# A change to a kernel

A Trainium2 kernel in raw Bass. Each change is traced through the code before it is run; then its result is given, and at the end why.

## The inputs

From the reference program:

~~~python
D_MODEL = 1024
BATCH = 1
SEQ = 512
DEPTH = 2
CONV_WIDTH = 512
CONV_KSIZE = 3
ATTN_HEADS = 8
HEAD_DIM = 64
ATTN_WIDTH = ATTN_HEADS * HEAD_DIM
IDX_HEADS = 8
IDX_DIM = 64
INDEX_TOPK = 256
Q_BLOCK = 128
ROPE_THETA = 10000.0
POOL_WINDOWS = (2, 4, 8, 16)
POOL_GROUPS = 4
POOL_WIDTH = 512
POOL_GROUP_DIM = POOL_WIDTH // POOL_GROUPS
N_BRANCHES = 3
RMS_EPS = 1e-6
IN_SPLITS = (CONV_WIDTH, CONV_WIDTH, CONV_WIDTH, CONV_WIDTH,
             ATTN_WIDTH, ATTN_WIDTH, ATTN_WIDTH, ATTN_WIDTH,
             IDX_HEADS * IDX_DIM, IDX_DIM, IDX_HEADS,
             POOL_WIDTH, POOL_WIDTH,
             N_BRANCHES * D_MODEL)
IN_WIDTH = 4 * CONV_WIDTH + 4 * ATTN_WIDTH + IDX_HEADS * IDX_DIM + IDX_DIM + IDX_HEADS + 2 * POOL_WIDTH + N_BRANCHES * D_MODEL
GRID_W = 64
ATT_Q_HEADS = 8
ATT_KV_HEADS = 2
ATT_Q_W = ATT_Q_HEADS * HEAD_DIM
ATT_KV_W = ATT_KV_HEADS * HEAD_DIM
HY_WIDTH = 512
HY_ORDER = 2
HY_BANDS = 16
HY_EMB = 1 + 2 * HY_BANDS
HY_FFN = 64
def setup_inputs(seed=0):
    out = dict(first_inputs(seed))
    for name, value in second_inputs(seed + 1).items():
        if name != "x":
            out[name + "_2"] = value
    return out
def setup_inputs(seed=0):
    import zlib
    import numpy as np
    out = dict(_drawn_inputs(seed))
    spreads = {}
    factors = {'q_norm_g': 4.753,
     'k_norm_g': 5.339,
     'ln_mix_2': 3.471,
     'attn_qnorm_2': 8.0,
     'attn_knorm_2': 8.0,
     'hy_b1_2': 8.0,
     'hy_b2_2': 6.286,
     'hy_b3_2': 5.17,
     'hy_freq_2': 8.0,
     'gla_b_lr_2': 3.3,
     'gla_onorm_2': 7.817,
     'ln_x_2': 8.0,
     'ln_mem_2': 8.0,
     'x_qnorm_2': 8.0,
     'x_knorm_2': 8.0,
     'ln_mlp_2': 5.617}
    for name, (base, spread) in spreads.items():
        noise = np.random.default_rng([zlib.crc32(name.encode()), seed]).standard_normal(out[name].shape)
        drawn = base * np.exp(spread * noise) if base else spread * noise
        out[name] = __import__('jax').numpy.asarray(drawn.astype(out[name].dtype))
    for name, factor in factors.items():
        out[name] = (out[name] * factor).astype(out[name].dtype)
    return out
~~~

## The kernel

This version passes the check below. Parts that the changes do not touch are left out, as marked.

~~~python
import numpy as np
import concourse.bass as bass
from concourse import mybir
from contextlib import ExitStack
SEQ = 512
CUT = 512
DM = 1024
EPS = 1e-6
NEG = -1e30
GONE = -3e38
BIG = 3e38
MAGIC = 12582912.0
# ... lines 13 to 32 left out
        self.sem, self.n, self.at = sem, 0, {}
    def up(self, *tags):
        self.n += 1
        for t in tags:
            self.at[t] = (self.sem, self.n)
        return self.sem, 1
class Landing:
    def __init__(self, sems):
        self.sems, self.n, self.at = sems, 0, {}
    def up(self, tag):
        i = self.n % len(self.sems)
        self.at[tag] = (self.sems[i], 16 * (self.n // len(self.sems) + 1))
        self.n += 1
        return self.sems[i], 16
# ... lines 47 to 51 left out
    def wait_ge(self, sig, tag):
        if tag in sig.at:
            self.value(*sig.at[tag])
        else:
            sig.at[tag] = (None, 0)
# ... lines 57 to 66 left out
class Unit:
    def __init__(self, kind, *a, src=None, w=(), pj=False, s=False, t=False, o=False):
        self.kind, self.a, self.src, self.w = kind, a, src, list(w)
        self.pj, self.s, self.t, self.o = pj, s, t, o
        self.w0 = None
def vector_splits(u):
    return False
def pe_time(u):
    k, n = u.kind, len(u.w)
    if k in ("vtok", "gvtok", "xv", "xk"):
        return 2.8 if k[0] == "x" else 5.5
    if k == "by":
        return 2.8
    if k == "inv":
        return 3.5
    if k in ("fspec", "uspec"):
        return 3.4
    if n:
# ... lines 85 to 91 stand in the diff
    if k == "ikw":
        return [(("ik", a[0]), 1.2)]
    if k == "iwrope":
        return [(("ik", a[0]), 4.0)]
    if k == "iqrope":
        return [(("iq", *a), 3.8)]
    if k == "idx":
        l, c, i = a
        return [(("iqrope", l, c), 3.2), (("iwrope", l), 3.8), (("idx", l, c, i - 1) if i > 1 else ("idx", l, c - 1, 3), 1.5)]
    if k == "vtok" and a[1] == 0:
        return [(("idx", a[0], 3, 3), 1.8), (("rt", a[0]), 0.5)]
    if k == "sel":
        l, i, r = a
        return [(("sel", l, i, r - 1) if r else ("sel", l, i - 1, 16), 2.4 + 0.2 * i), (("idx", l, 3, 3), 3.0)]
    if k == "k" and a[0] == "b":
        return [(("ysplit", a[1], 1, 1), 4.0)]
    if k == "gate" and a[0] == "b" and a[2] == 1:
        return [(("ysplit", a[1], 1, 1), 4.0)]
# ... lines 110 to 129 left out
    if k == "pv":
        return [(("tr", *a, 3), 1.4), (("atty", *a[1:2], a[2] - 1) if a[0] == "a" else ("bsplit", a[1], a[2] - 1), 1.6)]
    if k == "atty":
        return [(("pv", "a", *a), 0.6), (("agate", *a), 2.0)]
    if k == "bsplit":
        return [(("inv", a[0], 1, 3), 0.0), (("pv", "b", *a), 0.6), (("pbc", *a), 0.9)]
    if k == "by":
        ab, l, br, c = a[:4]
        return [(("split", ("YA", "YB", "YC")[br], (ab, l), 3), 2.0)]
    if k == "pp":
        return [(("pu", *a), 1.0 + 1.7 * (a[1] + 1))]
    if k == "pmix":
        return [(("pp", *a), 5.0)]
    if k == "gscan":
        return [(("gfront", *a, 1), 6.5)]
    if k == "gexp":
        return [(("gscan", a[0], a[1]), 5.0)]
    if k == "gmul":
        return [(("gexp", *a), 3.2), (("gq", a[0], a[1]), 1.2)]
    if k == "gturn":
        return [(("gmul", *a, 1), 3.0)]
    if k == "gstate":
# ... lines 152 to 162 stand in the diff
        l, hp, hh = a
        return [(("gnorm", l, hp), 3.0 + 0.7 * hh), (("go", *a), 1.8)]
    if k == "mnorm":
        return [(("msq", a[0]), 5.0)]
    if k == "msplit":
        return [(("mnorm", a[0]), 2.8 + 1.6 * a[1])]
    if k == "xkss":
        return [(("xk", *a, 1), 1.8)]
    if k == "xk":
        return [(("msplit", a[0], 3), 2.6)]
    if k == "xq":
        return [(("xsc", a[0], a[1] - 2), 0.0)]
    if k == "xqss":
        return [(("xq", *a, 1), 2.8)]
    if k == "xsc":
        l, hd = a
        return [(("xqss", l, hd), 0.5), (("xsc", l, hd - 1), 6.0)]
    if k == "xnrm":
        return [(("xsc", *a), 5.0)]
    if k == "xtr":
        return [(("xnrm", *a), 2.0)]
    if k == "xpv":
        return [(("xtr", a[0], a[1]), 1.4)]
# ... lines 186 to 266 left out
def order_of_work(steps):
# ... lines 268 to 298 left out
    def block_one(l):
        n = l
        H = ("H", n)
        A = ("a", l)
# ... lines 303 to 317 left out
        main = [proj("iq", l, 0, src=H, w=[(*A, "iq", 0)]), Unit("ikw", l, t=True), Unit("iwrope", l)]
        for c in range(4):
            if c < 3:
                main.append(proj("iq", l, c + 1, src=H, w=[(*A, "iq", c + 1)]))
            main.append(Unit("iqrope", l, c))
            main += [Unit("idx", l, c, i, s=True) for i in (1, 2, 3)]
        main += [Unit("rt", n, pj=True)]
        main += [Unit("vtok", l, j, src=H, w=[(*A, "v", j)], s=(j == 0), t=(j == 0)) for j in range(4)]
# ... lines 326 to 330 left out
        main += qk(0)
        for c in range(4):
            nxt = qk(c + 1) if c < 3 else []
            for i in range(4):
                main.append(Unit("sc", "a", l, c, i, s=True))
                main += nxt[:2]
                nxt = nxt[2:]
                if i:
                    main.append(Unit("tr", "a", l, c, i - 1, t=True))
                main.append(Unit("nrm", "a", l, c, i))
            main += nxt
            main.append(proj("agate", l, c, src=H, w=[(*A, "agate", c)]))
            main.append(Unit("tr", "a", l, c, 3, t=True))
            main.append(Unit("pv", "a", l, c, o=True))
            main += [Unit("atty", l, c), Unit("split", "YB", A, c)]
        out = after_norm(n, first) + merged(main, sel, side, picks=PICKS["one"])
# ... lines 347 to 354 left out
    def mix_second(l):
        x = 2 + 3 * l
        H = ("H", x)
        B = ("b", l)
# ... lines 359 to 377 left out
        for o, f in enumerate((f0, f1)):
# ... lines 379 to 388 left out
                Unit("kss", "b", l, 0, pj=True), Unit("vturn", l, t=True), Unit("kbc", "b", l, 0, pj=True),
                Unit("krope", "b", l, 0)] + qc(0)
        main = head
        for c in range(4):
            nxt = qc(c + 1) if c < 3 else []
            for i in range(4):
                main.append(Unit("sc", "b", l, c, i, s=True))
                main += nxt[:1]
                nxt = nxt[1:]
                if i:
                    main.append(Unit("tr", "b", l, c, i - 1, t=True))
            main += [Unit("tr", "b", l, c, 3, t=True), Unit("pbc", l, c, pj=True), Unit("pv", "b", l, c, o=True), Unit("bsplit", l, c)]
        out += merged(tokens, filters, parts, main, gates, gated("b", l, x, 1, ("YB", B), True, False), picks=PICKS["hyena"])
        main = [Unit("rt", x, pj=True), proj("lr", l, src=H, w=[(*B, "lr", 0)])]
        main += [Unit("gfront", l, 0, d, pj=True) for d in range(2)]
        main += [Unit("gscan", l, 0)]
        main += [Unit("gvtok", l, j, src=H, w=[(*B, "gv", j)], s=(j == 0), t=(j == 0)) for j in range(4)]
        for hp in range(2):
# ... lines 407 to 414 stand in the diff
            main += [Unit("gout", l, hp, s=True, o=True), Unit("gnorm", l, hp)]
            main += [proj("go", l, hp, hh, src=H, w=[(*B, "go", 2 * hp + hh)]) for hh in range(2)]
            for hh in range(2):
                main += [Unit("gback", l, hp, hh, pj=True), Unit("split", "YC", B, 2 * hp + hh)]
        out += merged(main, gated("b", l, x, 0, ("YA", B), False, False), picks=PICKS["gla"])
        last = [Unit("gld", l)]
        for c in range(8):
            last.append(proj("by", "b", l, 2, c, False, True, src=("YC", B), w=[(*B, "br", 2, c)]))
            if c:
                last.append(Unit("split", "M", B, c - 1))
        last += [Unit("split", "M", B, 7)] + out_product(x, "wo", l, "b", ("M", B))
        return out + merged(memory(l), last, picks=PICKS["memory"])
    def memory(l):
        B = ("b", l)
        out = [Unit("mld", l), Unit("msq", l), Unit("mnorm", l, pj=True)] + [Unit("msplit", l, j) for j in range(4)]
        for hd in range(4):
            out += [Unit("xk", l, hd, kk, src=("MN", l), w=[(*B, "xk", 2 * hd + kk)], pj=True) for kk in range(2)]
            out += [Unit("xkss", l, hd, pj=True)]
        for half in range(2):
            out += [Unit("xv", l, half, j, src=("MN", l), w=[(*B, "xv", half, j)], t=(j == 0)) for j in range(4)]
        return out
    def cross(l):
        x = 3 + 3 * l
        H = ("H", x)
        B = ("b", l)
        def xq(hd):
            return [proj("xq", l, hd, kk, src=H, w=[(*B, "xq", 2 * hd + kk)]) for kk in range(2)] + [
                Unit("xqss", l, hd, pj=True)]
# ... lines 443 to 448 left out
        sc = [Unit("xsc", l, hd, s=True) for hd in range(4)]
        nrm = [Unit("xnrm", l, hd) for hd in range(4)]
        tr = [Unit("xtr", l, hd, t=True) for hd in range(4)]
        projections = [q[hd][kk] for hd in range(4) for kk in range(2)]
        sums = [q[hd][2] for hd in range(4)]
# ... lines 454 to 456 left out
    def mlp(l, aux):
        x = 4 + 3 * l
        H = ("H", x)
        out = []
        for half in range(2):
# ... lines 462 to 504 left out
def program(nc, ins, place, out, steps=8):
    ctx = ExitStack()
    with ctx:
        def fixed(name, shape, dt=fp32):
            return ctx.enter_context(nc.sbuf_tensor(name, shape, dt))
        H = fixed("H", [128, 8, 2, 512], fp32r)
        WRAW = fixed("WRAW", [128, NRAW, 1024])
        WSP = fixed("WSP", [128, NSP, 2, 1024], fp32r)
        RN = fixed("RN", [128, 512])
        ACC = fixed("ACC", [128, 512])
        def at(first, name, n, dt=fp32):
# ... lines 516 to 528 left out
        FS = at(32, "FS0", 8), at(24, "FS1", 8)
        SKB, FACC, HYT, W3 = (at(48, "SK0", 1), at(64, "SK1", 1)), at(49, "FACC", 2), at(51, "HYT", 2), at(53, "W3", 2)
        HID, WIN, FT = at(55, "HID", 1), at(56, "WIN", 2), at(58, "FT", 4)
        US, TS = (at(53, "US0", 4), at(61, "US1", 4)), at(57, "TS", 4)
        FMT = at(50, "FMT", 5)
        YBC, YAB, MB = at(0, "YBC", 8, fp32r), at(8, "YAB", 8, fp32r), at(24, "MB", 16, fp32r)
        MBG = at(24, "MBG", 16)
        MSB = at(16, "MSB", 8)
        COSB, SINB, KB, VB, QB = at(24, "COSB", 1), at(25, "SINB", 1), at(26, "KB", 2), at(28, "VB", 1), at(29, "QB", 2)
        VF, RXB, PB, PTB, GB = at(35, "VF", 1), at(31, "RXB", 4), at(36, "PB", 4), at(40, "PTB", 8), at(61, "GB", 3)
        WL, LR, RST, GV = at(64, "WL", 1), at(25, "LR", 1), at(26, "RST", 1), at(27, "GV", 4)
        LG, ES, GKQ = at(31, "LG", 4), at(35, "ES", 4), at(39, "GKQ", 2)
        KI, QD, AM, SS = at(41, "KI", 2), at(43, "QD", 2), at(45, "AM", 4), at(49, "SS", 4)
        GS = at(53, "GS", 4)
        MN, MT, KM, VM = at(8, "MN", 8, fp32r), at(57, "MT", 4), at(49, "KM", 4), at(53, "VM", 4)
        MACC, KSQ = at(46, "MACC", 1), at(44, "KSQ", 2)
        YX, XQ, XSQ, XP, XPT = at(8, "YX", 16, fp32r), at(24, "XQ", 4), at(28, "XSQ", 4), at(32, "XP", 8), at(40, "XPT", 4)
        YM, XN, MR = at(0, "YM", 32, fp32r), at(32, "XN", 8), at(40, "MR", 4)
# ... lines 547 to 553 stand in the diff
        IW = fixed("IW", [128, 32])
        banks = [ctx.enter_context(nc.psum_tensor(f"B{i}", [128, 512], fp32)) for i in range(8)]
        S0, S1, T0, T1, O = 3, 4, 5, 6, 7
# ... lines 557 to 563 stand in the diff
        mm_done = Signal(sem("s_mm_done"))
        act_done = Signal(sem("s_act_done"))
        dve_done = Signal(sem("s_dve_done"))
        pool_done = Signal(sem("s_pool_done"))
        hi_done = Signal(sem("s_hi_done"))
        lo_done = Signal(sem("s_lo_done"))
        raw_in = [Landing([sem(f"s_raw{i}")]) for i in range(NRAW)]
        landed = Landing([sem(f"s_landed{i}") for i in range(40)])
        s_out = sem("s_out")
        signals = [mm_done, act_done, dve_done, pool_done, hi_done, lo_done, landed] + raw_in
        plan = order_of_work(steps)
        weights = [k for u in plan for k in u.w]
        NW = len(weights)
        def par(name, i=0, rows=128):
            c = place["par", name] + i
            return PAR[0:rows, c:c + 1]
        def rope_number(ab, what, c):
            if ab == "a":
# ... lines 582 to 668 left out
        for u in plan:
            if u.pj:
                bank_of[(u.kind, *u.a)] = (u.pj - 1) % 3
                pj_engine[u.pj] = u.kind in ("cgate", "pgate", "q", "k", "qss", "kss", "agate", "gate", "facmm", "go", "xq", "xqss", "xk", "xkss", "mnorm", "park", "tokv",
# ... lines 673 to 689 left out
        def index_bank(c, i, hh):
            return ((S0, S1), (T1, O))[(3 * c + i - 1) % 2][hh]
# ... lines 692 to 695 left out
        def token_slice(i):
            return slice((0, 2, 1, 3)[i], 512, 4)
        def tensor(e):
            w = Waits(e)
            drained = {}
            def take(b, sig, tag):
                if b in drained:
                    w.wait_ge(*drained[b])
                drained[b] = (sig, tag)
                return banks[b]
            def take_pj(u):
                return take((u.pj - 1) % 3, act_done if pj_engine[u.pj] else dve_done, ("pj", u.pj))
# ... lines 708 to 711 left out
            def project(u):
                b = take_pj(u) if u.pj else take(merge_bank(u.a[0], u.a[3]), dve_done, ("lo", "M", u.a[0:2], u.a[3]))
# ... lines 714 to 716 left out
                for g in range(len(u.w)):
# ... lines 718 to 720 left out
                    for k in range(kn):
                        rh, rl, tag = src[k0 + k]
                        w.wait_ge(dve_done, tag)
                        if n == 256:
                            cut = slice(256 * (k % 2), 256 * (k % 2) + 256)
# ... lines 726 to 732 left out
            def by_token(u, j, bs, ntok, cut):
# ... lines 734 to 736 left out
                for tq in range(ntok):
                    for kk in range(2):
# ... lines 739 to 741 left out
                        sl = slice(cut * kk + 128 * tq, cut * kk + 128 * tq + 128)
                        R = [x[:, 4 * kk:4 * kk + 4, :].rearrange("p a c -> p (a c)") for x in (hi, lo)]
                        x = mm3(banks[bs[tq]][:, :], (lh[:, sl], ll[:, sl]), R, k == 0, k == 7)
# ... lines 745 to 749 left out
            w.wait_ge(landed, "cst")
            for u in plan:
# ... lines 752 to 754 left out
                elif k in ("vtok", "gvtok"):
                    if a[1] == 0:
                        for i, b in enumerate((S0, S1, T0, T1)):
                            take(b, act_done, ("tok", k, a[0], i))
                    by_token(u, a[1], (S0, S1, T0, T1), 4, 0)
                elif k == "xv":
                    l, half, j = a
                    if j == 0:
                        for i, b in enumerate((T0, T1)):
                            take(b, act_done, ("xvout", l, half, i))
                    by_token(u, j, (T0, T1), 2, 256)
# ... lines 766 to 782 left out
                elif k == "ikw":
                    b = take(T0, dve_done, ("ikw", *a))
# ... lines 785 to 789 left out
                elif k == "idx":
# ... lines 791 to 794 left out
                    for hh in range(2):
                        half = slice(64 * hh, 64 * hh + 64)
                        b = take(index_bank(c, i, hh), dve_done, ("score", l, 3 * c + i - 1, hh))
                        e.matmul(b[:, 0:n], QA[half, c % 2, 128 * i:128 * i + 128], KA[half, 1, 0:n], start=True,
                                 stop=True).then_inc(*mm_done.up(("idx", l, c, i, hh)))
                elif k in ("qss", "kss"):
                    ab, l, c = a
                    b = take_pj(u)
                    for n, what in enumerate(("q", "k") if ab == "a" else ("q",) if k == "qss" else ("k",)):
# ... lines 804 to 815 left out
                elif k == "gback":
# ... lines 817 to 819 left out
                elif k == "sc":
# ... lines 821 to 827 left out
                    for hh in range(2):
                        half = slice(64 * hh, 64 * hh + 64)
                        if ab == "a":
                            b = take((S0, S1)[hh], dve_done, ("smax", ab, l, c, i, hh))
                            q, kk = QA[half, c % 2, 128 * i:128 * i + 128], KA[half, c % 2, 0:n]
                        else:
                            b = take(score_bank(ab, i, hh), act_done, ("exp", ab, l, c, i, hh))
                            q, kk = QB[half, c % 2, 128 * i:128 * i + 128], KB[half, (c // 2 + hh) % 2, :]
                        e.matmul(b[:, 0:n], q, kk, start=True, stop=True).then_inc(*mm_done.up(("sc", ab, l, c, i, hh)))
                elif k == "tr":
# ... lines 838 to 840 left out
                    for hh in range(2):
                        b = take((T0, T1)[hh], (dve_done, act_done)[hh], ("pt", ab, l, c, i, hh))
# ... lines 843 to 850 left out
                elif k == "pv":
                    ab, l, c = a
                    PT = PTA if ab == "a" else PTB
                    b = take(O, dve_done, ("lo", "YB", ("a", l), c) if ab == "a" else ("bsplit", l, c))
# ... lines 855 to 863 left out
                    x.then_inc(*mm_done.up(("pv", *a)))
# ... lines 865 to 875 left out
                elif k == "filt":
                    l, o, tq, d = a
                    b = take((S0, S1)[d], dve_done, ("fbank", *a))
# ... lines 879 to 888 left out
                elif k in ("tokv", "tokx"):
                    l, i = a
                    b = take_pj(u) if u.pj else take((T0, T1, O)[i], act_done, (k, *a))
# ... lines 892 to 894 left out
                elif k in ("fspec", "uspec"):
# ... lines 896 to 905 left out
                    if n == 0:
                        for q, bank in enumerate((S0, S1, O, T0)):
                            by_act = q == 2 or k == "uspec" and q == 0
                            b = take(bank, act_done if by_act else dve_done, ("even", q, k, l, o))
                            x = e.matmul(b[:, :], table[:, 4 * (q // 2) + q % 2, :], right(q % 2, q // 2), start=True, stop=True)
                            x.then_inc(*mm_done.up(("even", q, k, l, o), *([(k, *a)] if q == 3 else [])))
                    else:
                        for sin, bank in enumerate((S0, S1) if j2 == 0 else (O, T0)):
                            b = take(bank, dve_done, ("half", 2 * sin + 1, k, l, o, j2))
# ... lines 915 to 925 left out
                elif k == "hyout":
                    l, c = a
                    b = take((T0, T1)[c % 2], dve_done, (k, *a))
                    w.wait_ge(dve_done, ("hyv", l, 1, 3))
                    turn(b, [HV[:, i, 128 * c:128 * c + 128] for i in range(4)], 4, (k, *a))
                elif k == "vturn":
                    b = take(T0, act_done, (k, *a))
# ... lines 933 to 942 left out
                elif k == "gturn":
                    l, hp = a
                    for d in range(2):
                        b = take((T0, T1)[d], (act_done, dve_done)[d], ("kd", l, hp, d))
                        w.wait_ge(dve_done, ("gmul", l, hp, d))
                        turn(b, [LG[:, 2 * hp + d, 128 * i:128 * i + 128] for i in range(4)], 4, ("gturn", l, hp, d))
                elif k == "gstate":
                    l, hp, d = a
                    bs = [take(b, dve_done, ("grun", l, hp, d)) for b in (S0, S1)]
                    w.wait_ge((act_done, dve_done)[d], ("kd", l, hp, d))
                    w.wait_ge(act_done, ("tok", "gvtok", l, 3))
                    kd = ES[:, 2 * hp + d, :]
                    for n in range(8):
                        rows = slice(64 * (n % 2), 64 * (n % 2) + 64)
                        for hh in range(2):
                            x = e.matmul(bs[n % 2][64 * hh:64 * hh + 64, 128 * (n // 2):128 * (n // 2) + 128],
                                         kd[rows, 128 * (n // 2) + 64 * hh:128 * (n // 2) + 64 * hh + 64],
# ... lines 960 to 978 stand in the diff
                        for hh in range(2):
                            e0 = 256 * hp + 128 * hh
                            e.matmul(bs[hh][:, out_], AM[:, 2 * hh, out_], GV[:, i, e0:e0 + 128], start=True, stop=False)
                        states = [(n, d) for d in range(2) for n in (2 * i, 2 * i + 1) if (n, d) not in ((0, 0), (7, 1))]
                        for n, d in states:
                            rows = slice(64 * (n % 2), 64 * (n % 2) + 64)
                            last = (n, d) == [s for s in states if s[0] == n][-1]
                            for hh in range(2):
                                half = slice(64 * hh, 64 * hh + 64)
                                x = e.matmul(bs[hh][rows, out_], QD[half, d, 64 * n:64 * n + 64],
                                             SS[half, 2 * d + n // 4, 128 * (n % 4):128 * (n % 4) + 128], start=False, stop=last)
                    x.then_inc(*mm_done.up((k, *a)))
                elif k == "mnorm":
                    b = take_pj(u)
                    w.wait_ge(dve_done, ("macc", a[0], 3))
                    e.matmul(b[:, 0:256], ones, MACC[:, 0, 0:256], start=True, stop=False)
                    e.matmul(b[:, 0:256], ones, MACC[:, 0, 256:512], start=False, stop=True).then_inc(*mm_done.up((k, *a)))
                elif k == "xkss":
                    l, hd = a
                    b = take_pj(u)
                    for kk in range(2):
                        w.wait_ge(act_done, ("xksq", l, hd, kk))
                        x = e.matmul(b[:, 0:256], ones, KSQ[:, kk, 0:256], start=kk == 0, stop=kk == 1)
                    x.then_inc(*mm_done.up((k, *a)))
                elif k == "xqss":
# ... lines 1004 to 1011 left out
                elif k == "xsc":
# ... lines 1013 to 1015 left out
                    for i in range(4):
                        if i % 2 == 0:
                            b = take((S0, S1)[i // 2], act_done, ("xexp", l, hd, i + 1))
# ... lines 1019 to 1021 left out
                        if i % 2:
                            x.then_inc(*mm_done.up(("xsc", l, hd, i // 2)))
                elif k == "xtr":
                    l, hd = a
                    w.wait_ge(dve_done, ("xnrm", l, hd, 3))
                    for kk in range(2):
                        b = take((T0, T1)[kk], (dve_done, act_done)[kk], ("xpt", l, hd, kk))
                        turn(b, [XP[:, 4 * (hd % 2) + i, 128 * kk:128 * kk + 128] for i in range(4)], 4, ("xtr", l, hd, kk))
# ... lines 1030 to 1040 left out
        def scalar(e):
# ... lines 1042 to 1059 left out
            w.wait_ge(landed, "cst")
# ... lines 1061 to 1065 left out
            for u in plan:
# ... lines 1067 to 1150 left out
                elif k in ("vtok", "gvtok") and a[1] == 3:
# ... lines 1152 to 1155 left out
                    V = VA4 if k == "vtok" else GV
                    for i, b in enumerate((S0, S1, T0, T1)):
                        e.activation(V[:, i, :], banks[b][:, :], ACT.Copy, scale=SM[:, n % 2, i:i + 1]).then_inc(
                            *act_done.up(("tok", k, l, i)))
                elif k == "vturn":
                    w.wait_ge(mm_done, (k, *a))
                    e.activation(VB[:, 0, :], banks[T0][:, :], ACT.Copy).then_inc(*act_done.up((k, *a)))
# ... lines 1163 to 1212 left out
                elif k == "tr":
# ... lines 1214 to 1216 left out
                    if i == 0 and c:
                        w.wait_ge(mm_done, ("pv", ab, l, c - 1))
                    w.wait_ge(mm_done, ("tr", ab, l, c, i, 1))
                    e.activation(PT[:, 4:4 + nk, 128 * i:128 * i + 128],
                                 banks[T1][:, 0:128 * nk].rearrange("p (k q) -> p k q", q=128), ACT.Copy).then_inc(
# ... lines 1222 to 1237 left out
                elif k in ("tokv", "tokx"):
# ... lines 1239 to 1242 left out
                    b = pj(u) if u.pj else banks[(T0, T1, O)[i]]
                    e.activation((HV if k == "tokv" else HX)[:, i, :], b[:, :], ACT.Copy).then_inc(
                        *act_done.up((k, *a), *([("pj", u.pj)] if u.pj else [])))
                elif k in ("fspec", "uspec"):
# ... lines 1247 to 1252 left out
                    for h, b in enumerate((S0, O)):
# ... lines 1254 to 1267 left out
                elif k == "gexp":
# ... lines 1269 to 1272 left out
                    if hp:
                        w.wait_ge(mm_done, ("gout", l, 0))
                    w.wait_ge(dve_done, ("scan", l, hp, d))
                    e.activation(KI[:, d, :], B, ACT.Exp, scale=-1.0 / 16).then_inc(*act_done.up(("gki", *a)))
                    e.activation(QD[:, d, :], B, ACT.Exp, scale=1.0 / 16).then_inc(*act_done.up(("gqd", *a)))
                    if hp:
                        w.wait_ge(dve_done, ("grun", l, 0, d))
# ... lines 1280 to 1283 left out
                elif k == "gturn":
                    l, hp = a
                    w.wait_ge(mm_done, ("gturn", l, hp, 0))
                    e.activation(ES[:, 2 * hp, :], banks[T0][:, :], ACT.Copy).then_inc(*act_done.up(("kd", l, hp, 0)))
                elif k == "gout":
                    l, hp = a
                    w.wait_ge(mm_done, (k, *a))
                    for hh, b in enumerate((O, S0)):
# ... lines 1292 to 1294 left out
                elif k == "gnorm":
# ... lines 1296 to 1306 left out
                elif k == "mnorm":
# ... lines 1308 to 1314 left out
                elif k == "xk":
                    l, hd, kk = a
                    if hd:
                        w.wait_ge(mm_done, ("xkss", l, hd - 1))
# ... lines 1319 to 1323 left out
                elif k == "xkss":
# ... lines 1325 to 1330 left out
                elif k == "xv" and a[2] == 3:
                    l, half, j = a
                    w.wait_ge(mm_done, (k, *a))
                    for i, b in enumerate((T0, T1)):
                        e.activation(VM[:, 2 * i + half, :], banks[b][:, :], ACT.Copy).then_inc(*act_done.up(("xvout", l, half, i)))
                elif k == "xq":
                    l, hd, kk = a
                    if hd > 1:
                        w.wait_ge(mm_done, ("xsc", l, hd - 2, 1))
# ... lines 1340 to 1342 left out
                elif k == "xqss":
# ... lines 1344 to 1349 left out
                elif k == "xsc":
# ... lines 1351 to 1353 left out
                    if hd > 1:
                        w.wait_ge(mm_done, ("xtr", l, hd - 2, 1))
# ... lines 1356 to 1359 left out
                elif k == "xtr":
# ... lines 1361 to 1363 left out
                    w.wait_ge(mm_done, ("xtr", l, hd, 1))
                    e.activation(XPT[:, 2 * (hd % 2) + 1, :], banks[T1][:, :], ACT.Copy).then_inc(*act_done.up(("xpt", l, hd, 1)))
        def gpsimd(e):
# ... lines 1367 to 1380 left out
            for u in plan:
# ... lines 1382 to 1428 left out
                        e.tensor_tensor(HX[:, j, :], HX[:, j, :], FACC[:, 0, :], ALU.mult).then_inc(*pool_done.up((k, l, j)))
                elif k == "uim":
                    l, o, j2, part = a
                    s = (l, o, j2)
                    U, F = spectrum("uspec", o, j2), spectrum("fspec", o, j2)
                    t3, t4 = terms(j2)[2:]
                    if part == 0:
                        w.wait_ge(pool_done, ("im1", l, o, 0) if j2 else ("facc", l, 1, 3, 1))
                        w.wait_ge(dve_done, ("half", 1, "uspec", *s))
                        e.tensor_tensor(t3, U[1], F[1], ALU.mult).then_inc(*pool_done.up(("m0", *s)))
                        w.wait_ge(dve_done, ("half", 3, "uspec", *s))
                        e.tensor_tensor(t4, U[3], F[3], ALU.mult).then_inc(*pool_done.up(("m1", *s)))
                        w.wait_ge(pool_done, ("m1", *s))
                        e.tensor_tensor(t3, t3, t4, ALU.subtract).then_inc(*pool_done.up(("re1", *s)))
                    else:
                        w.wait_ge(pool_done, ("re1", *s))
                        e.tensor_tensor(F[1], U[3], F[1], ALU.mult).then_inc(*pool_done.up(("m2", *s)))
                        e.tensor_tensor(F[3], U[1], F[3], ALU.mult).then_inc(*pool_done.up(("m3", *s)))
# ... lines 1447 to 1461 stand in the diff
                    t = MR[:, c % 4, :]
                    e.tensor_tensor(t, t, t, ALU.mult).then_inc(*pool_done.up((k, *a)))
        def vector(e):
            w = Waits(e)
            def by_factor(u, o, n=None):
                w.wait_ge(mm_done, (u.kind, *u.a))
                return e.tensor_tensor(o, pj(u)[:, :], RN[:, :], ALU.mult)
            def in_bank(u):
                w.wait_ge(mm_done, (u.kind, *u.a))
                e.tensor_tensor(pj(u)[:, :], pj(u)[:, :], RN[:, :], ALU.mult).then_inc(*dve_done.up(("scaled", u.pj)))
            def rest(hi, lo, src, *tags):
                e.tensor_tensor(lo, src, hi.bitcast(fp32), ALU.subtract).then_inc(*dve_done.up(*tags))
            def rope(ab, l, what, c):
                x, o = rope_tiles(ab, what, c)[0], turned_tile(ab, what, c)
                cos, sin = (COSA, SINA) if ab == "a" else (COSB, SINB)
                t = (ab, l, what, c)
                w.wait_ge(landed, ("cos", ab, l))
# ... lines 1479 to 1487 left out
            def spread_keys(ab, l, c):
                wide = rope_tiles(ab, "k", c)[1].rearrange("p (n f) -> p n f", f=64)
                w.wait_ge(dve_done, ("k8", ab, l, c))
                e.tensor_copy(wide, k_factors(ab, c).unsqueeze(2).to_broadcast([128, 8, 64])).then_inc(
                    *dve_done.up(("kspread", ab, l, c)))
            def short_conv(src, ready, o, w3, mid, *tags):
# ... lines 1494 to 1496 left out
                for n, j in enumerate(taps):
                    d = j - mid
                    a, b = (slice(-d, 512), slice(0, 512 + d)) if d < 0 else (slice(0, 512 - d), slice(d, 512))
# ... lines 1500 to 1502 left out
            def sine(l, h, b, fr):
# ... lines 1504 to 1514 left out
                for i, c in enumerate((c1, c2, c3)):
# ... lines 1516 to 1527 left out
            w.wait_ge(landed, "cst")
# ... lines 1529 to 1532 left out
            for u in plan:
# ... lines 1534 to 1598 left out
                elif k == "bsplit":
# ... lines 1600 to 1602 left out
                    w.wait_ge(mm_done, ("pv", "b", l, c))
# ... lines 1604 to 1643 left out
                elif k == "ikw":
                    w.wait_ge(mm_done, (k, *a))
                    e.tensor_scalar(IW[:, :], banks[T0][:, 0:32], 8.0 ** -0.5, None, ALU.mult).then_inc(*dve_done.up((k, *a)))
# ... lines 1647 to 1667 left out
                elif k == "sel":
# ... lines 1669 to 1671 left out
                    if r == 0:
                        w.wait_ge(dve_done, ("score", l, 8 + i, 1))
                        e.tensor_tensor(z[:, 128 * i:n], z[:, 128 * i:n], causal, ALU.add).then_inc(*dve_done.up(("m", l, i, -1)))
# ... lines 1675 to 1710 left out
                elif k == "sc":
# ... lines 1712 to 1714 left out
                    if ab == "a":
                        bias = BIAS[:, i - 1, 0:n] if i else causal
# ... lines 1717 to 1741 left out
                elif k == "tr":
                    ab, l, c, i = a
                    if ab == "b":
# ... lines 1745 to 1753 left out
                        e.tensor_copy(wide, m[:, 6:8].unsqueeze(2).to_broadcast([128, 2, 64])).then_inc(
# ... lines 1755 to 1757 left out
                    if i == 0 and c:
                        w.wait_ge(mm_done, ("pv", ab, l, c - 1))
                    w.wait_ge(mm_done, ("tr", ab, l, c, i, 0))
                    e.tensor_copy(PT[:, 0:nk, 128 * i:128 * i + 128],
                                  banks[T0][:, 0:128 * nk].rearrange("p (k q) -> p k q", q=128)).then_inc(
                        *dve_done.up(("pt", ab, l, c, i, 0)))
                elif k == "atty":
                    l, c = a
                    w.wait_ge(act_done, ("agate", l, c))
                    w.wait_ge(mm_done, ("pv", "a", l, c))
# ... lines 1768 to 1794 left out
                elif k == "fm0":
                    l = a[0]
                    if not l:
                        w.wait_ge(mm_done, ("pv", "a", 1, 3))
# ... lines 1799 to 1838 left out
                elif k in ("fspec", "uspec"):
                    l, o, n = a
                    if n == 0:
                        X, Z = spectrum(k, o, 0), spectrum(k, o, 1)
                        for h, (b0, b1) in enumerate(((S0, S1), (O, T0))):
# ... lines 1844 to 1861 left out
                    for h, b in enumerate((S0, S1) if j2 == 0 else (O, T0)):
# ... lines 1863 to 1868 left out
                        e.tensor_tensor(X[2 * h + 1], p, q, ALU.subtract).then_inc(*dve_done.up(("half", 2 * h + 1, k, *s)))
# ... lines 1870 to 1884 left out
                elif k == "ysplit":
                    l, o, j2 = a
                    F, T = spectrum("fspec", o, j2), terms(j2)
                    for h, (p, q, ready) in enumerate(((T[0], T[2], "re"), (F[2], F[3], "im"))):
# ... lines 1889 to 1900 left out
                elif k == "hyout":
# ... lines 1902 to 1905 left out
                    e.tensor_tensor(xp, banks[(T0, T1)[c % 2]][:, :].rearrange("p (e h n) -> p e h n", e=2, h=2), xp,
# ... lines 1907 to 1947 left out
                elif k == "gexp":
                    l, hp, d = a
                    lg, B = LG[:, 2 * hp + d, :], ES[:, 2 * hp + d, :]
                    B3 = B.rearrange("p (n c) -> p n c", c=64)
                    last = B3[:, :, 63:64] if d == 0 else B3[:, :, 0:1]
                    w.wait_ge(dve_done, ("scan", l, hp, d))
                    e.tensor_tensor(lg.rearrange("p (n c) -> p n c", c=64), last.to_broadcast([128, 8, 64]), B3,
                                    ALU.subtract).then_inc(*dve_done.up(("gdiff", *a)))
                elif k == "gmul":
                    l, hp, d = a
                    lg = LG[:, 2 * hp + d, :]
                    w.wait_ge(dve_done, ("gq", l, hp))
                    w.wait_ge(act_done, ("gkd", *a))
                    e.tensor_tensor(KI[:, d, :], KI[:, d, :], GKQ[:, 0, :], ALU.mult).then_inc(*dve_done.up(("gki", *a)))
                    e.tensor_tensor(QD[:, d, :], QD[:, d, :], GKQ[:, 1, :], ALU.mult).then_inc(*dve_done.up(("gqd", *a)))
                    e.tensor_tensor(lg, lg, GKQ[:, 0, :], ALU.mult).then_inc(*dve_done.up((k, *a)))
                elif k == "gturn":
                    l, hp = a
                    w.wait_ge(act_done, ("gkd", l, hp, 1))
# ... lines 1967 to 1979 stand in the diff
                    w.wait_ge(act_done, ("gdec", *a))
                    if hp:
                        w.wait_ge(mm_done, ("gout", l, 0))
                    at_ = [SS[:, 2 * d + n // 4, 128 * (n % 4):128 * (n % 4) + 128] for n in range(8)]
                    seq = list(range(7)) if d == 0 else list(range(7, 0, -1))
                    for j, n in enumerate(seq):
                        nx = n + 1 if d == 0 else n - 1
                        ds = banks[(S0, S1)[n % 2]][:, 128 * (n // 2):128 * (n // 2) + 128]
                        if j == 0:
                            x = e.tensor_copy(at_[nx], ds)
                        else:
                            w.wait_ge(dve_done, ("grun0", *a, j - 1))
                            x = e.scalar_tensor_tensor(at_[nx], at_[n], SM[:, 12 + d, n:n + 1], ds, ALU.mult, ALU.add)
                        x.then_inc(*dve_done.up(("grun0", *a, j), *([("grun", *a)] if j == 6 else [])))
                elif k == "gout":
                    for hh in range(2):
                        w.wait_ge(act_done, ("gsq", *a, hh))
                        e.reduce_sum(SM[:, 11, 4 * hh:4 * hh + 4], GS[:, hh, :].rearrange("p (i e) -> p i e", e=128), AX.X).then_inc(
                            *dve_done.up(("gsum", *a, hh)))
                elif k == "gnorm":
# ... lines 2000 to 2003 left out
                    for hh, b in enumerate((O, S0)):
                        o = banks[b][:, :].rearrange("p (i e) -> p i e", e=128)
                        f = r[:, 4 * hh:4 * hh + 4].unsqueeze(2).to_broadcast([128, 4, 128])
                        e.tensor_tensor(GS[:, hh, :].rearrange("p (i e) -> p i e", e=128), o, f, ALU.mult).then_inc(
                            *dve_done.up(("gscaled", *a, hh)))
                elif k == "gback":
# ... lines 2010 to 2021 left out
                elif k == "mnorm":
# ... lines 2023 to 2036 left out
                elif k == "xkss":
# ... lines 2038 to 2045 left out
                elif k == "xqss":
# ... lines 2047 to 2052 left out
                elif k == "xsc":
# ... lines 2054 to 2057 left out
                    for h in range(2):
                        w.wait_ge(mm_done, ("xsc", l, hd, h))
# ... lines 2060 to 2062 left out
                    w.wait_ge(dve_done, ("xqss", l, hd))
# ... lines 2064 to 2074 left out
                elif k == "xtr":
# ... lines 2076 to 2078 left out
                    w.wait_ge(mm_done, ("xtr", l, hd, 0))
                    e.tensor_copy(XPT[:, 2 * (hd % 2), :], banks[T0][:, :]).then_inc(*dve_done.up(("xpt", l, hd, 0)))
# ... lines 2081 to 2093 left out
        def sync(e):
# ... lines 2095 to 2107 left out
            def exchange(ab, l, what, c, sig, tag):
# ... lines 2109 to 2117 left out
                for i in range(4):
                    if ab == "a":
                        o, s = slice(32 * i, 32 * i + 32), slice(32 * (i ^ 1), 32 * (i ^ 1) + 32)
                        load(xr[o], x[s], ("rot", ab, l, what, c, i))
                    else:
                        o, s = slice(32 * i, 32 * i + 16), slice(32 * i + 16, 32 * i + 32)
# ... lines 2124 to 2126 left out
            load(CST[:, :, :], ins["cst"], "cst")
# ... lines 2128 to 2130 left out
            for u in plan:
# ... lines 2132 to 2229 left out
                elif k == "gld":
                    l = a[0]
                    w.wait_ge(mm_done, ("gout", l, 1))
# ... lines 2233 to 2270 left out
            s.n = 0
        block = ctx.enter_context(nc.Block())
        @block.tensor
        def _(e):
            tensor(e)
        @block.vector
        def _(e):
            vector(e)
        @block.scalar
        def _(e):
            scalar(e)
        @block.gpsimd
        def _(e):
            gpsimd(e)
        @block.sync
        def _(e):
            sync(e)
# ... lines 2288 to 2302 stand in the diff
    ang = np.arange(512, dtype=f)[:, None] * inv[None, :]
    rope[0, 0] = np.cos(ang).T[(p % 64) % 32]
    rope[0, 1] = np.sin(ang).T[(p % 64) % 32] * np.where(p % 64 < 32, f(-1), f(1))[:, None]
    inv = (f(10000.0) ** (-np.arange(16, dtype=f) / f(16))).astype(f)
    t = np.arange(512)
    pos = np.stack([t // 64, t % 64], 1).astype(f)
    ang = (pos[:, :, None] * inv).astype(f)
    q = p % 64
    rope[1, 0] = np.cos(ang)[:, q // 32, q % 16].T
    rope[1, 1] = np.sin(ang)[:, q // 32, q % 16].T * np.where(p % 32 < 16, f(-1), f(1))[:, None]
    k["rope"] = rope
    cnt = np.zeros((4, 16), f)
    for g in range(4):
        cnt[g] = f(1) / np.minimum(np.arange(16) + 1, 2 << g).astype(f)
    k["cnt"] = np.broadcast_to(cnt.reshape(1, 64), (128, 64)).copy()
    L = 512
    tn = np.arange(L, dtype=f) / f(L - 1)
# ... lines 2320 to 2332 left out
def layout(x):
    k = tables()
    place = {}
    ins = {n: k[n] for n in ("cst", "rope", "cnt", "zpos", "win")}
# ... lines 2337 to 2353 left out
    for l in range(2):
# ... lines 2355 to 2357 left out
        for i, n in enumerate(names):
# ... lines 2359 to 2368 left out
        for br, n in enumerate(("w_out_conv", "w_out_attn", "w_out_pool")):
# ... lines 2370 to 2385 left out
        for br, n in enumerate(("w_br_attn_2", "w_br_hyena_2", "w_br_gla_2")):
# ... lines 2387 to 2391 left out
        for half in range(2):
# ... lines 2393 to 2398 left out
    for j in range(4):
        sl = slice(128 * j, 128 * j + 128)
        if j < 2:
            add("wd", ("dft", "f", j), np.concatenate([fm(k[n][:, sl]) for n in ("C", "Sn")], 1))
        add("wd", ("dft", "i", j), np.concatenate([fm(k[n].T[0:256, sl]) for n in ("C", "Sn")], 1))
# ... lines 2404 to 2410 left out
    def col(name, a):
        place["par", name] = sum(q.shape[1] for q in par)
        b = np.zeros((128, a.shape[1]), np.float32)
# ... lines 2414 to 2439 left out
    par.append(np.zeros((128, PB_COLS - n), np.float32))
# ... lines 2441 to 2443 left out
    w12 = np.zeros((2, 64, 128), np.float32)
# ... lines 2445 to 2465 left out
~~~

## The check

Each version is built for the chip and then run in the instruction-level simulator with its race detector on. The run must end, and the outputs must be finite and agree with the reference within bounds. A version can fail by a data race, a semaphore race, a deadlock, NaN or inf, wrong values, a read of memory that it has not written, or a refusal by the build. The simulator fills memory that was never written with NaN and refuses most reads of bytes that still belong to an earlier tile.

## Change 1, to the kernel above

~~~diff
--- before.py
+++ after.py
@@ -85,7 +85,7 @@
         return 5.5 * n
     return {"facmm": 0.9, "rt": 0.8, "pmix": 0.9, "idx": 0.4, "qss": 0.9, "kss": 0.9, "sc": 1.0, "tr": 0.9, "pv": 2.8, "fm1": 0.9,
             "fm2": 0.9, "kbc": 0.9, "pbc": 0.45, "filt": 0.9, "fsum": 0.9, "tokv": 0.5, "tokx": 0.5, "hyout": 0.5, "vturn": 0.5, "gfront": 0.9, "gturn": 0.9,
-            "gstate": 0.7, "ginside": 1.1, "gout": 3.7, "gback": 0.5, "mnorm": 0.9, "xkss": 0.9, "xqss": 0.9, "xsc": 3.4, "xtr": 0.9,
+            "gstate": 0.7, "ginside": 2.0, "gout": 3.7, "gback": 0.5, "mnorm": 0.9, "xkss": 0.9, "xqss": 0.9, "xsc": 3.4, "xtr": 0.9,
             "xpv": 1.8}.get(k, 0.0)
 def needs(u):
     k, a = u.kind, u.a
@@ -152,11 +152,12 @@
         l, hp, d = a
         return [(("gturn", l, hp), 1.5), (("gstate", l, hp, 0), 3.8)][:1 + d]
     if k == "ginside":
-        l, hp, hh = a
-        return [(("gturn", l, hp), 1.5), (("ginside", l, hp, 0), 1.8)][:1 + hh]
+        return [(("gturn", *a), 1.5)]
+    if k == "gblocks":
+        return [(("ginside", *a), 3.5)]
     if k == "gout":
         l, hp = a
-        return [(("gstate", l, hp, 1), 4.0), (("ginside", l, hp, 1), 5.2), (("gnorm", l, hp - 1), 1.6)]
+        return [(("gstate", l, hp, 1), 4.0), (("gblocks", l, hp), 1.5), (("gnorm", l, hp - 1), 1.6)]
     if k == "gnorm":
         return [(("gout", *a), 3.0)]
     if k == "gback":
@@ -407,8 +408,8 @@
             main += [proj("gk", l, hp, src=H, w=[(*B, "gk", hp)]), proj("gq", l, hp, src=H, w=[(*B, "gq", hp)])]
             main += [Unit("gexp", l, hp, 0), Unit("gexp", l, hp, 1), Unit("gmul", l, hp, 0), Unit("gmul", l, hp, 1)]
             main += [Unit("gturn", l, hp, t=True)]
-            main += [Unit("gstate", l, hp, 0, s=True), Unit("ginside", l, hp, 0, t=True), Unit("grun", l, hp, 0)]
-            main += [Unit("gstate", l, hp, 1, s=True), Unit("ginside", l, hp, 1, t=True), Unit("grun", l, hp, 1)]
+            main += [Unit("gstate", l, hp, 0, s=True), Unit("ginside", l, hp, t=True), Unit("grun", l, hp, 0)]
+            main += [Unit("gstate", l, hp, 1, s=True), Unit("gblocks", l, hp), Unit("grun", l, hp, 1)]
             if hp == 0:
                 main += [Unit("gfront", l, 1, d, pj=True) for d in range(2)]
                 main += [Unit("gscan", l, 1)]
@@ -547,7 +548,7 @@
         XLS = {0: PA, 1: PA, 2: at(40, "XLB", 4), 3: at(60, "XLC", 4)}
         SQA, SQB, SQC, SQD = at(49, "SQA", 2), at(62, "SQB", 2), at(44, "SQC", 2), at(47, "SQD", 2)
         fixed("ARENA", [128, ARENA, 512])
-        CST = fixed("CST", [128, 6, 128])
+        CST = fixed("CST", [128, 5, 128])
         PAR = fixed("PAR", [128, PB_COLS])
         EPSC = fixed("EPSC", [128, 2])
         SM = fixed("SM", [128, 16, 16])
@@ -557,7 +558,7 @@
         parked = nc.dram_tensor("parked", [2, 12, 128, 512], fp32, kind="Internal").ap()
         xs = [nc.dram_tensor(f"xs{i}", [8, 128, 512], fp32, kind="Internal").ap() for i in range(2)]
         eye, ones, pair = CST[:, 0, :], CST[:, 1, :], CST[:, 2, :]
-        causal, maskf, maskb = CST[:, 3, :], CST[:, 4, :], CST[:, 5, :]
+        causal, masks = CST[:, 3, :], CST[:, 4, :]
         eps = EPSC[:, 0:1]
         def sem(name):
             return ctx.enter_context(nc.semaphore(name))
@@ -960,19 +961,20 @@
                                          GV[rows, n // 2, 256 * hp + 128 * hh:256 * hp + 128 * hh + 128], start=True, stop=True)
                     x.then_inc(*mm_done.up((k, *a)))
                 elif k == "ginside":
-                    l, hp, hh = a
-                    half = slice(64 * hh, 64 * hh + 64)
+                    l, hp = a
+                    bs = [take(b, dve_done, ("gclamp", l, hp, hh)) for hh, b in enumerate((T0, T1))]
                     for d in range(2):
-                        b = take((T0, T1)[d], dve_done, ("gclamp", l, hp, hh, d))
-                        for i in range(4):
-                            sl = slice(128 * i, 128 * i + 128)
-                            x = e.matmul(b[:, sl], KI[half, d, sl], QD[half, d, sl], start=True, stop=True)
-                        x.then_inc(*mm_done.up(("ginside", l, hp, hh, d)))
+                        for n in range(8):
+                            sl = slice(64 * n, 64 * n + 64)
+                            for hh in range(2):
+                                half = slice(64 * hh, 64 * hh + 64)
+                                x = e.matmul(bs[hh][64 * (n % 2):64 * (n % 2) + 64, 256 * d + 64 * (n // 2):256 * d + 64 * (n // 2) + 64],
+                                             KI[half, d, sl], QD[half, d, sl], start=True, stop=True)
+                    x.then_inc(*mm_done.up((k, *a)))
                 elif k == "gout":
                     l, hp = a
                     bs = [take(b, dve_done, ("gscaled", l, hp, hh)) for hh, b in enumerate((O, S0))]
-                    w.wait_ge(pool_done, ("gmask", l, hp, 0))
-                    w.wait_ge(pool_done, ("gmask", l, hp, 1))
+                    w.wait_ge(dve_done, ("gmask", l, hp, 1, 1))
                     w.wait_ge(dve_done, ("grun", l, hp, 1))
                     for i in range(4):
                         out_ = slice(128 * i, 128 * i + 128)
@@ -1447,15 +1449,16 @@
                         w.wait_ge(pool_done, ("m3", *s))
                         e.tensor_tensor(F[3], F[3], F[1], ALU.add).then_inc(*pool_done.up(("im1", *s)))
                 elif k == "ginside":
-                    l, hp, hh = a
-                    for d in range(2):
-                        mk = (maskf if d == 0 else maskb).unsqueeze(1).to_broadcast([128, 4, 128])
-                        x = AM[:, 2 * hh + d, :].rearrange("p (i c) -> p i c", c=128)
-                        w.wait_ge(dve_done, ("gclamp", l, hp, hh, d))
-                        e.tensor_tensor(x, x, mk, ALU.mult).then_inc(*pool_done.up(("gm", l, hp, hh, d)))
-                    w.wait_ge(pool_done, ("gm", l, hp, hh, 1))
-                    e.tensor_tensor(AM[:, 2 * hh, :], AM[:, 2 * hh, :], AM[:, 2 * hh + 1, :], ALU.add).then_inc(
-                        *pool_done.up(("gmask", l, hp, hh)))
+                    l, hp = a
+                    mk = masks.rearrange("p (d c) -> p d c", d=2).unsqueeze(2).to_broadcast([128, 2, 4, 64])
+                    if hp == 0:
+                        w.wait_ge(mm_done, ("pv", "b", l, 3))
+                        for hh in range(2):
+                            e.memset(AM[:, 2 * hh, :], 0.0).then_inc(*pool_done.up(("gzero", l, hh)))
+                    for hh in range(2):
+                        x = AM[:, 2 * hh + 1, :].rearrange("p (d i c) -> p d i c", d=2, c=64)
+                        w.wait_ge(dve_done, ("gclamp", l, hp, hh))
+                        e.tensor_tensor(x, x, mk, ALU.mult).then_inc(*pool_done.up(("gm", l, hp, hh)))
                 elif k == "w1":
                     l, half, c = a
                     w.wait_ge(dve_done, (k, *a))
@@ -1967,13 +1970,27 @@
                     w.wait_ge(mm_done, ("gturn", l, hp, 1))
                     e.tensor_copy(ES[:, 2 * hp + 1, :], banks[T1][:, :]).then_inc(*dve_done.up(("kd", l, hp, 1)))
                 elif k == "ginside":
-                    l, hp, hh = a
-                    for d in range(2):
+                    l, hp = a
+                    w.wait_ge(mm_done, (k, *a))
+                    for hh, b in enumerate((T0, T1)):
                         if hp:
-                            w.wait_ge(mm_done, ("gout", l, 0))
-                        w.wait_ge(mm_done, ("ginside", l, hp, hh, d))
-                        e.tensor_scalar(AM[:, 2 * hh + d, :], banks[(T0, T1)[d]][:, :], BIG, -BIG, ALU.min, ALU.max).then_inc(
-                            *dve_done.up(("gclamp", l, hp, hh, d)))
+                            w.wait_ge(dve_done, ("gmask", l, 0, hh, 1))
+                        e.tensor_scalar(AM[:, 2 * hh + 1, :], banks[b][:, :], BIG, -BIG, ALU.min, ALU.max).then_inc(
+                            *dve_done.up(("gclamp", l, hp, hh)))
+                elif k == "gblocks":
+                    l, hp = a
+                    if hp:
+                        w.wait_ge(mm_done, ("gout", l, 0))
+                    for hh in range(2):
+                        x = AM[:, 2 * hh + 1, :].rearrange("p (d i c) -> p d i c", d=2, c=64)
+                        y = AM[:, 2 * hh, :].rearrange("p (i r c) -> p i r c", r=2, c=64)
+                        w.wait_ge(pool_done, ("gm", l, hp, hh))
+                        if not hp:
+                            w.wait_ge(pool_done, ("gzero", l, hh))
+                        for r in range(2):
+                            rows = slice(64 * r, 64 * r + 64)
+                            e.tensor_tensor(y[rows, :, r, :], x[rows, 0], x[rows, 1], ALU.add).then_inc(
+                                *dve_done.up(("gmask", l, hp, hh, r)))
                 elif k == "grun":
                     l, hp, d = a
                     w.wait_ge(mm_done, ("gstate", *a))
@@ -2288,15 +2305,14 @@
 def tables():
     f = np.float32
     k = {}
-    cst = np.zeros((128, 6, 128), f)
+    cst = np.zeros((128, 5, 128), f)
     p = np.arange(128)
     same = (p[:, None] // 64) == (p[None, :] // 64)
     cst[:, 0] = np.eye(128)
     cst[:, 1] = 1
     cst[:, 2] = same
     cst[:, 3] = np.where(p[None, :] <= p[:, None], 0, NEG)
-    cst[:, 4] = same & (p[:, None] <= p[None, :])
-    cst[:, 5] = same & (p[:, None] > p[None, :])
+    cst[:, 4] = np.where(p[None, :] < 64, p[:, None] % 64 <= p[None, :], p[:, None] % 64 > p[None, :] - 64)
     k["cst"] = cst
     rope = np.zeros((2, 2, 128, 512), f)
     inv = (f(1.0) / (f(10000.0) ** (np.arange(0, 64, 2, dtype=f) / f(64)))).astype(f)
~~~

### Trace

1. The hunks in order.
- `pe_time` and `needs`: cost of `ginside`, new entry `gblocks`; scheduling estimates.
- Plan: one `ginside(l, hp)` with `t=True`, new unit `gblocks(l, hp)`.
- `CST` shrinks to `[128, 5, 128]`; `masks = CST[:, 4, :]` replaces `maskf`, `maskb`.
- TensorE `ginside`: 32 matmuls of 64x64 into T0, T1, one increment; `gout` waits on `dve_done ("gmask", l, hp, 1, 1)`.
- GpSimd `ginside`: memset of `AM[:, 0]`, `AM[:, 2]`; mask multiply of `AM[:, 1]`, `AM[:, 3]`; the add leaves.
- VectorE `ginside` clamps two banks; `gblocks` adds into `AM[:, 2*hh]`.
- `tables`: new `cst[:, 4]`.

2. Matmul geometry. Output `bs[hh][64*(n%2):+64, 256*d + 64*(n//2):+64]`. d=0,n=0: partitions 0-63, columns 0-63. d=0,n=5: partitions 64-127, columns 128-191. d=1,n=7: partitions 64-127, columns 448-511. Sixteen (d, n) pairs tile 128x512 exactly, so the clamp reads no unwritten PSUM. Every matmul has `start=True, stop=True`; the Trainium skill, PSUM — Partial Sum Buffer, says such a matmul clears bits and leaves data, so earlier blocks survive. Do different row tiles share a bank? hh=0 (rows 0-63) writes only T0, hh=1 (rows 64-127) only T1, so each bank has one row tile. Operands start at partition 0 or 64, outputs at 0 or 64, which are legal tile positions.

3. One increment for both banks. The Trainium skill, TensorE: Matmul & The Clock Gate, states that matmuls end in program order, so the increment on the last matmul covers all 32. VectorE waits `w.wait_ge(mm_done, (k, *a))` = `("ginside", l, hp)`, the tag raised. KI and QD come from `gki`, `gqd` on VectorE; TensorE waited earlier in `gturn` on `("gmul", l, hp, 1)`, the latest count of those six instructions. The next user of T0/T1 waits for `("gclamp", l, hp, hh)` through `take`, and VectorE raises both tags. At entry, `take` waits for the `kd` copies out of T0 (ScalarE) and T1 (VectorE).

4. Values. `masks` viewed as (d, c): d=0 gives `p%64 <= c`, d=1 gives `p%64 > c`, equal to the diagonal blocks of the old masks. The view `p (d i c)` has i = 256/64 = 4 and matches column `256*d + 64*i + c`. Partition half r holds chunk n = 2i+r. `y[rows, :, r, :]` is column `128*i + 64*r + c`, the diagonal block read by `AM[:, 2*hh, out_]`. Off-diagonal blocks are zeroed at hp=0 and never rewritten by these lines, so they hold for hp=1. Both inputs `x[rows, 0]`, `x[rows, 1]` start on the same partition. All GpSimd operands are SBUF, four dimensions. The masked products are now never computed, and the clamp stays.

5. Clamp write into `AM[:, 1]`, `AM[:, 3]`. For hp=1 the earlier accessors are the GpSimd multiply and the `gblocks` reads of hp=0. `("gmask", l, 0, hh, 1)` follows both, since `gblocks` waited on `gm`. The dropped wait on `("gout", l, 0)` guarded slots that `gout` reads; it reads only `AM[:, 2*hh]`, and `gblocks` carries that wait for hp=1. For hp=0 the first clamp writes slot 46 after `gturn` and the matmuls, where the old first write to 46 stood; slot 48 is written one `grun` earlier than before, behind the same chain through `gmul`, `gturn`.

6. Memset against earlier tenants. `AM = at(45, "AM", 4)`, so the memset writes slots 45 and 47. Its only wait is `w.wait_ge(mm_done, ("pv", "b", l, 3))`. `PTB = at(40, "PTB", 8)` covers 40-47; its writers are the `pt` copies and its reader is `pv`, so the last `pv` closes this tenant, provided `pv` waits for the copies in lines 855-863, which are left out. Which other names cover 45 or 47? `SQC = at(44, .., 2)` covers 44-45 and `SQD = at(47, .., 2)` covers 47-48. Their users are left out. `KSQ` (44-45) and `MACC` (46) belong to `memory(l)`, planned after the merge holding `gout(l, 1)`. `XN`, `MR`, `XLB`, `XPT` end at 43 or belong to other phases. `FS`, `US`, `TS`, `HYT`, `FACC` lie at 24-39 or from 49 up; `SK0` is 48. The base of `HV` and `HX` is left out.

7. Does GpSimd now run ahead of a tenant? Before the change the first write to slot 45 came from VectorE after TensorE's `ginside`, so it followed all earlier TensorE work and the VectorE work that TensorE or VectorE had waited for. The memset follows only `pv(b, l, 3)` and the waits GpSimd itself made earlier. After that `pv`, the `hyena` merge may still hold `hyout`, `split` and gated units, and `bsplit(l, 3)`. `bsplit` reads bank O and writes `YBC`/`YAB` region or `GB`, by lines left out. If the q/k squares sit in `SQB` or `SQC`, `qss(l, 3)` precedes `sc(l, 3, ·)` and thus `pv(l, 3)`, and the wait covers them. If `HV` or `HX` reaches slot 45 or 47, its accesses must be ordered before the memset. The printed lines show no such overlap; the question stays open on unseen lines.

8. Is the tag known? `("pv", *a)` with a = ("b", l, 3) is raised at `x.then_inc(*mm_done.up(("pv", *a)))`, planned before the GLA part. No cycle arises: GpSimd waits for an earlier unit.

9. `gblocks` and `gout`. VectorE waits `("gm", l, hp, hh)` and, for hp=0, `("gzero", l, hh)` before writing `y`, so memset precedes add. `pool_done` counts for hp=0 run gzero0, gzero1, gm0, gm1, each attached to its instruction. Memsets and multiplies touch disjoint slots. `gout` waits on the last of four adds, `("gmask", l, hp, 1, 1)`; the VectorE queue is strict FIFO and the count includes the three earlier increments. Through that tag TensorE also follows the memsets. The four adds write disjoint bytes.

10. Removed waits and deadlock. Removed: `("gm", l, hp, hh, 1)` before the GpSimd add, replaced by the VectorE wait; the two `pool_done gmask` waits, replaced in `gout`. VectorE order for hp=0: clamp, `grun 0`, `gblocks`, `grun 1`. TensorE order: `gstate 0`, `ginside`, `gstate 1` (waits `grun 0` via `take`), `gout`. `gblocks` waits on GpSimd, which waits on the clamp earlier in VectorE's stream. Every wait here points to an earlier unit or to an earlier step of the same one. `gexp` for hp=1 rewrites KI, QD after `("gout", l, 0)`, which follows `ginside` on TensorE. For l=1 the zeros are written again at hp=0.

11. Constants. `load(CST[:, :, :], ins["cst"], "cst")` has five planes on both sides. The printed GpSimd lines have no wait for `cst`, but `gclamp` follows VectorE's wait on `landed "cst"`. SBUF use shrinks by 512 bytes per partition. The changed costs can reorder the merge with the gated units, whose lines are left out.

12. Weighing. Geometry, masks, bank use and tags all close on printed lines. The riskiest new access is the memset of slots 45 and 47, closed for `PTB` by `w.wait_ge(mm_done, ("pv", "b", l, 3))`; an unseen tenant there that nothing orders before the memset would give a data race, possible but not shown. The forecast is a pass.

Verdict before the run: it passes the check (chance of passing: 70 in 100).

### Result

The version passed the check.

## Why change 1 passed

A near version failed with a data race:

~~~text
PsumBankConflict: PSUM bank conflict (core 0): PE WRITE(B7) and the earlier PE WRITE(B7) both use PSUM bank 7, partitions 64-95, and nothing orders them: the earlier instruction is PE instruction #6386 and engine PE is only synchronized with PE instructions through #6369. PSUM collision: two Tensor Engine matmuls from different row tiles (stationary operands at SBUF partitions 64 and 0, tiling mode 64x64) write the same PSUM bank quadrant (partitions 64-127 and 64-127) without ordering. The PE array runs different row tiles of one tiling mode concurrently; on trn2 this is NRT error 1004 (PSUM_COLLISION) at 4 or more fp32 columns per matmul and silently wrong sums at 1-2 columns.
[cut]
~~~

From that version to this one (the hunks that bear on the fault; 2 others are left out):

~~~diff
--- before.py
+++ after.py
@@ -973,15 +975,11 @@
                     l, hp = a
                     bs = [take(b, dve_done, ("gscaled", l, hp, hh)) for hh, b in enumerate((O, S0))]
-                    w.wait_ge(pool_done, ("gmask", l, hp, 0))
-                    w.wait_ge(pool_done, ("gmask", l, hp, 1))
+                    w.wait_ge(dve_done, ("gmask", l, hp, 1, 1))
                     w.wait_ge(dve_done, ("grun", l, hp, 1))
                     for i in range(4):
                         out_ = slice(128 * i, 128 * i + 128)
-                        for n in (2 * i, 2 * i + 1):
-                            rows = slice(64 * (n % 2), 64 * (n % 2) + 64)
-                            for hh in range(2):
-                                e0 = 256 * hp + 128 * hh
-                                e.matmul(bs[hh][rows, out_], AM[rows, 2 * hh, 64 * i:64 * i + 64], GV[rows, i, e0:e0 + 128],
-                                         start=True, stop=False)
+                        for hh in range(2):
+                            e0 = 256 * hp + 128 * hh
+                            e.matmul(bs[hh][:, out_], AM[:, 2 * hh, out_], GV[:, i, e0:e0 + 128], start=True, stop=False)
                         states = [(n, d) for d in range(2) for n in (2 * i, 2 * i + 1) if (n, d) not in ((0, 0), (7, 1))]
                         for n, d in states:
@@ -1454,11 +1452,12 @@
                     l, hp = a
                     mk = masks.rearrange("p (d c) -> p d c", d=2).unsqueeze(2).to_broadcast([128, 2, 4, 64])
+                    if hp == 0:
+                        w.wait_ge(mm_done, ("pv", "b", l, 3))
+                        for hh in range(2):
+                            e.memset(AM[:, 2 * hh, :], 0.0).then_inc(*pool_done.up(("gzero", l, hh)))
                     for hh in range(2):
-                        x = AM[:, 2 * hh, :].rearrange("p (d i c) -> p d i c", d=2, c=64)
+                        x = AM[:, 2 * hh + 1, :].rearrange("p (d i c) -> p d i c", d=2, c=64)
                         w.wait_ge(dve_done, ("gclamp", l, hp, hh))
                         e.tensor_tensor(x, x, mk, ALU.mult).then_inc(*pool_done.up(("gm", l, hp, hh)))
-                        w.wait_ge(pool_done, ("gm", l, hp, hh))
-                        e.tensor_tensor(AM[:, 2 * hh, 0:256], AM[:, 2 * hh, 0:256], AM[:, 2 * hh, 256:512], ALU.add).then_inc(
-                            *pool_done.up(("gmask", l, hp, hh)))
                 elif k == "w1":
                     l, half, c = a
@@ -1973,10 +1972,24 @@
                 elif k == "ginside":
                     l, hp = a
+                    w.wait_ge(mm_done, (k, *a))
+                    for hh, b in enumerate((T0, T1)):
+                        if hp:
+                            w.wait_ge(dve_done, ("gmask", l, 0, hh, 1))
+                        e.tensor_scalar(AM[:, 2 * hh + 1, :], banks[b][:, :], BIG, -BIG, ALU.min, ALU.max).then_inc(
+                            *dve_done.up(("gclamp", l, hp, hh)))
+                elif k == "gblocks":
+                    l, hp = a
                     if hp:
                         w.wait_ge(mm_done, ("gout", l, 0))
-                    w.wait_ge(mm_done, (k, *a))
-                    for hh, b in enumerate((T0, T1)):
-                        e.tensor_scalar(AM[:, 2 * hh, :], banks[b][:, :], BIG, -BIG, ALU.min, ALU.max).then_inc(
-                            *dve_done.up(("gclamp", l, hp, hh)))
+                    for hh in range(2):
+                        x = AM[:, 2 * hh + 1, :].rearrange("p (d i c) -> p d i c", d=2, c=64)
+                        y = AM[:, 2 * hh, :].rearrange("p (i r c) -> p i r c", r=2, c=64)
+                        w.wait_ge(pool_done, ("gm", l, hp, hh))
+                        if not hp:
+                            w.wait_ge(pool_done, ("gzero", l, hh))
+                        for r in range(2):
+                            rows = slice(64 * r, 64 * r + 64)
+                            e.tensor_tensor(y[rows, :, r, :], x[rows, 0], x[rows, 1], ALU.add).then_inc(
+                                *dve_done.up(("gmask", l, hp, hh, r)))
                 elif k == "grun":
                     l, hp, d = a
~~~

The rule comes from the Trainium skill, PSUM — Partial Sum Buffer, and the near version's message agrees with it: two row tiles of one tiling mode must not write one bank quadrant unordered.

The near version's `gout` read the packed blocks directly, `AM[rows, 2 * hh, 64 * i:64 * i + 64]` into `bs[hh][rows, out_]`. For odd n and hh=0, the stationary operand starts at partition 64 and writes `O`, which is bank 7, partitions 64-127. The state matmul with `QD[half, d, ...]`, hh=0, starts at partition 0 and writes the same partitions. That matches the message's "partitions 64 and 0", and no other two writes of this `gout` fit it.

The passing version has `e.matmul(bs[hh][:, out_], AM[:, 2 * hh, out_], ...)`, one 128-row operand, so every 64x64 write into `bs[hh]` comes from row tile `64 * hh` alone. `ginside` follows the same rule: hh picks both bank and rows.

The full-height form needs a block-diagonal `AM[:, 2 * hh]`. The memset supplies the zeros and `gblocks` the diagonal. `("gm", l, hp, hh)`, counted after `gzero`, orders memset before add, and `("gmask", l, hp, 1, 1)` orders both before `gout`. On a chip: not run.

The trace in hindsight. The forecast was right. Step 2 settled the banks of `ginside`, "each bank has one row tile", with steps 4 and 9 closing zeros and ordering. The same test was not applied to `gout`, where the near version failed.

Step 3 holds: `("gmul", l, hp, 1)` is the last of the six VectorE instructions. Step 4 is false in "The masked products are now never computed": only the products between the two chunks of a 128-row block are dropped, while inside each 64x64 block the masked entries are still computed, clamped and multiplied by zero in `e.tensor_tensor(x, x, mk, ALU.mult)`. Its "four dimensions" fits the multiply, not the memset, whose operand `AM[:, 2 * hh, :]` has two. Neither slip touches the verdict.

Steps 6, 7 and 11 rested on left-out lines. The run settles for the simulator that no unseen tenant of slots 45 or 47 raced with the memset.

To carry over. When 128-row matmuls are split into 64x64 tiles, list for each PSUM bank the start partition of every stationary operand that writes it, consumers such as `gout` included, and check that one bank quadrant sees one row tile per tiling mode or has a wait or an explicit drain between them.
